# A change to a kernel

A Trainium2 kernel in raw Bass. Each change is traced through the code before it is run; then its result is given, and at the end why.

## The inputs

From the reference program:

~~~python
D_MODEL = 1024
BATCH = 1
SEQ = 512
DEPTH = 2
CHUNK = 64
NORM_EPS = 1e-6
L2_EPS = 1e-6
D_FF = 2816
MACARON_WEIGHT = 0.5
DN_HEADS = 4
DN_HEAD_DIM = 128
DN_WIDTH = DN_HEADS * DN_HEAD_DIM
CONV_K = 4
SWA_Q_HEADS = 8
SWA_KV_HEADS = 2
SWA_GROUP = SWA_Q_HEADS // SWA_KV_HEADS
SWA_HEAD_DIM = 64
SWA_Q_WIDTH = SWA_Q_HEADS * SWA_HEAD_DIM
SWA_KV_WIDTH = SWA_KV_HEADS * SWA_HEAD_DIM
SWA_WINDOW = 128
WINDOW_CHUNKS = SWA_WINDOW // CHUNK
ROPE_THETA = 10000.0
MIX_SPLIT_SIZES = (DN_WIDTH, DN_WIDTH, DN_WIDTH, DN_WIDTH, DN_HEADS, DN_HEADS,
                   SWA_Q_WIDTH, SWA_KV_WIDTH, SWA_KV_WIDTH, D_MODEL, D_MODEL)
MIX_IN_WIDTH = sum(MIX_SPLIT_SIZES)
kernel_name = "hybrid_gdn_swa_macaron_block"
_drawn_inputs = setup_inputs
def setup_inputs(seed: int = 0) -> dict:
    key = jax.random.key(seed)
    ks = jax.random.split(key, 24)
    f32 = jnp.float32
    def dense(k, fan_in, fan_out):
        return jax.random.normal(k, (DEPTH, fan_in, fan_out), f32) * fan_in ** -0.5
    def gain(k, n):
        return 1.0 + 0.02 * jax.random.normal(k, (DEPTH, n), f32)
    dt = jnp.exp(jax.random.uniform(ks[10], (DEPTH, DN_HEADS), f32, math.log(1e-3), math.log(1e-1)))
    return {
        "x": jax.random.normal(ks[0], (BATCH, SEQ, D_MODEL), f32),
        "ffn1_pre_norm": gain(ks[1], D_MODEL),
        "ffn1_w_in": dense(ks[2], D_MODEL, 2 * D_FF),
        "ffn1_w_out": dense(ks[3], D_FF, D_MODEL),
        "ffn1_post_norm": gain(ks[4], D_MODEL),
        "mix_pre_norm": gain(ks[5], D_MODEL),
        "mix_w_in": dense(ks[6], D_MODEL, MIX_IN_WIDTH),
        "dn_conv_w": jax.random.normal(ks[7], (DEPTH, CONV_K, 3 * DN_WIDTH), f32) * CONV_K ** -0.5,
        "dn_a_log": jnp.log(jax.random.uniform(ks[8], (DEPTH, DN_HEADS), f32, 1.0, 16.0)),
        "dn_dt_bias": dt + jnp.log(-jnp.expm1(-dt)),
        "dn_out_norm": gain(ks[9], DN_HEAD_DIM),
        "swa_sinks": jax.random.normal(ks[11], (DEPTH, SWA_Q_HEADS), f32),
        "w_branch_a": dense(ks[12], DN_WIDTH, D_MODEL),
        "w_branch_b": dense(ks[13], SWA_Q_WIDTH, D_MODEL),
        "mix_w_out": dense(ks[14], D_MODEL, D_MODEL),
        "mix_post_norm": gain(ks[15], D_MODEL),
        "ffn2_pre_norm": gain(ks[16], D_MODEL),
        "ffn2_w_in": dense(ks[17], D_MODEL, 2 * D_FF),
        "ffn2_w_out": dense(ks[18], D_FF, D_MODEL),
        "ffn2_post_norm": gain(ks[19], D_MODEL),
    }
def setup_inputs(seed=0):
    import zlib
    import numpy as np
    out = dict(_drawn_inputs(seed))
    spreads = {}
    factors = {'ffn1_post_norm': 2.955,
     'dn_out_norm': 8.839,
     'swa_sinks': 8.0,
     'ffn2_pre_norm': 4.145,
     'ffn2_post_norm': 16.281,
     'mix_post_norm': 3.0}
    for name, (base, spread) in spreads.items():
        noise = np.random.default_rng([zlib.crc32(name.encode()), seed]).standard_normal(out[name].shape)
        drawn = base * np.exp(spread * noise) if base else spread * noise
        out[name] = jnp.asarray(drawn.astype(out[name].dtype))
    for name, factor in factors.items():
        out[name] = (out[name] * factor).astype(out[name].dtype)
    return out
~~~

## The kernel

This version passes the check below. Parts that the changes do not touch are left out, as marked.

~~~python
import concourse.bass as bass
from concourse import mybir
from contextlib import ExitStack
DEPTH, SEQ, D, FF = 2, 512, 1024, 2816
P = 128
KT = D // P
FT = FF // P
TT = SEQ // P
CH = 64
NCH = SEQ // CH
H = 4
EPS = 1e-6
DK_SCALE = float(P) ** -0.5
SWA_SCALE = float(CH) ** -0.5
RING = 4
RAWS = 2
A_CHUNKS = (FT // 2) * (KT // 2)
B_CHUNKS = FT
M_CHUNKS = 56
LAST = 4
LAYER_CHUNKS = 2 * (A_CHUNKS + B_CHUNKS) + M_CHUNKS
CHUNK_A = (0, A_CHUNKS + B_CHUNKS + M_CHUNKS)
CHUNK_M = A_CHUNKS + B_CHUNKS
M_UNITS = 36 * 4 + 4 * 2 + 8 * 4 + 8
LAYER_UNITS = 2 * (4 * A_CHUNKS + B_CHUNKS) + M_UNITS
UNIT_A = (0, 4 * A_CHUNKS + B_CHUNKS + M_UNITS)
UNIT_M = 4 * A_CHUNKS + B_CHUNKS
FFN_TILES, M_TILES = 2 * FT, 16
LAYER_TILES = 2 * FFN_TILES + M_TILES
TILE_A = (0, FFN_TILES + M_TILES)
TILE_M = FFN_TILES
HALVES = range(16, 20)
def ends(L, n):
    return L == DEPTH - 1 and n == 2
def m_unit(j):
    return UNIT_M + (4 * j if j < 16 else 64 + 2 * (j - 16) if j < 20 else 72 + 4 * (j - 20) if j < 48 else 184 + (j - 48))
G_PRE = (0, 16, 8)
C_CONV = 24
C_ONORM = 72
C_ALOG, C_DT, C_SINK = 73, 77, 81
C_BA = 85
NPAR = C_BA + 64
K_ID, K_ONE, K_TRI, K_STRICT, K_HEAD = (P * i for i in range(5))
# ... lines 44 to 46 left out
K_LEV = K_I8 + 8
LEVELS = (4, 5)
TOP = LEVELS[-1]
K_UP, K_BLK = K_LEV + 64 * len(LEVELS), K_LEV + 64 * len(LEVELS) + 64
NCONST = K_BLK + 64
SB = 16
def mix_steps():
    s = {j: [] for j in range(M_CHUNKS)}
    s[3] = [("evac", 0), ("evac", 1), ("ba",), ("evac", 2), ("evac", 3), ("conv", 0)]
    s[4] = [("bat",), ("gprep",), ("silu", 0), ("conv", 1)]
    s[5] = [("gsum",), ("conv", 2), ("silu", 1)]
    s[6] = [("conv", 3), ("silu", 2), ("decay", 0), ("decay", 1)]
    s[7] = [("evac", 4), ("evac", 5), ("evac", 6), ("evac", 7), ("silu", 3), ("off", 0), ("off", 1), ("conv", 4)]
    s[8] = [("ktr", 0), ("ktr", 1), ("conv", 5), ("silu", 4)]
    s[9] = [("ktr", 2), ("ktr", 3), ("knorm",), ("conv", 6), ("silu", 5)]
    s[10] = [("conv", 7), ("silu", 6), ("kk", 0), ("kk", 1)]
    s[11] = [("evac", 8), ("evac", 9), ("evac", 10), ("evac", 11), ("silu", 7), ("kk", 2), ("kk", 3), ("conv", 8)]
    s[12] = [("conv", 9), ("silu", 8)]
    s[13] = [("conv", 10), ("silu", 9)]
    s[14] = [("conv", 11), ("silu", 10), ("solve",)]
    s[15] = [("evac", 12), ("evac", 13), ("evac", 14), ("evac", 15), ("silu", 11), ("swap", 0), ("swap", 1)]
    s[16] = [("vtr", 0), ("swap", 2), ("rope", 0), ("rope", 1)]
    s[17] = [("vtr", 1), ("swap", 3), ("zb",), ("vtr", 2)]
    s[18] = [("qk", 0), ("qk", 1), ("rope", 2), ("rope", 3), ("vtr", 3)]
    s[19] = [("evac", 16), ("evac", 17), ("swap", 4), ("invp", 0, 4), ("invp", 1, 4), ("rope", 4)]
    s[20] = [("kmask",), ("vwin", 0), ("invd", 0, 4), ("qtr", 0), ("invd", 1, 4)]
    s[21] = [("invp", 0, 5), ("vwin", 1), ("invp", 1, 5), ("qtr", 1), ("qk", 2), ("amask",)]
    s[22] = [("invd", 0, 5), ("invd", 1, 5), ("sc", 0)]
    s[23] = [("evac", i) for i in range(18, 22)] + [("zcp",), ("vx", 0), ("vx", 1)]
    s[22].insert(0, ("qtr", 2))
    s[23].insert(4, ("qtr", 3))
    s[24] = [("zx", 0), ("zx", 1), ("lq",)]
    s[25] = [("qk", 3), ("wt", 0), ("wt", 1)]
    s[26] = [("wt", 2), ("wt", 3)]
    for n in range(NCH):
        if n:
            s[22 + n].append(("sc", n))
        s[23 + n].insert(0, ("scn", n))
        s[24 + n].append(("pt", n))
        s[25 + n].append(("pv", n))
    for t in range(TT):
        s[25 + 3 * t].append(("sv", t))
        s[26 + 3 * t].append(("so", t))
        s[27 + 3 * t].append(("on", t))
        s[28 + 3 * t].insert(0, ("onm", t))
        s[29 + 3 * t].append(("otr", t))
    for i in range(4):
        s[24 + i].append(("zsilu", i))
    for g in range(4):
# ... lines 96 to 105 left out
MIX_STEPS = mix_steps()
def banks_of(step):
    k, x = step[0], (step[1] if len(step) > 1 else 0)
    if k in ("ba", "bat", "gsum", "vwin", "sc", "qtr"):
        return (5,)
    if k == "vtr":
        return ((5, 4, 6, 7)[x],)
    if k in ("decay", "vx"):
        return (6 + x,)
    if k == "off":
        return (4 + x,)
    if k == "ktr":
        return ((6, 7, 4, 6)[x],)
    if k == "kk":
        return ((7, 4, 6, 5)[x],)
    if k == "qk":
        return ((2, 3, 7, 5)[x],)
    if k == "invp":
        return (4,) if x == 0 else (6,)
    if k == "zx":
        return (4,) if x == 0 else (7,)
    if k == "invd":
        return ((7, 4) if x == 0 else (6, 7))[:1 if step[2] == LEVELS[0] else 2]
    if k == "wt":
        return (7,) if x % 2 == 0 else (4,)
    if k == "pt":
        return (6,)
    if k == "pv":
        return (7,)
    if k in ("sv", "otr"):
        return (4,)
    if k == "so":
        return ((7,) if x else ()) + (6,) + ((4,) if x < TT - 1 else ())
    return ()
def count_uses():
    seen, use = {b: 0 for b in (2, 3, 4, 5, 6, 7)}, {}
    for j in range(M_CHUNKS):
        for step in MIX_STEPS[j]:
            for b in banks_of(step):
                use[step, b] = seen[b]
                seen[b] += 1
    return use, seen
USE, USES = count_uses()
def block_cols(v, lev, odd):
    s = 1 << lev
    names = " ".join("pabcd"[:len(v.shape) - 1])
    w = v.rearrange(f"{names} (n o s) -> {names} n o s", o=2, s=s)
    return w[:, :, odd, :] if len(v.shape) == 2 else w[:, :, :, odd, :]
def half_cols(v, lev):
    return v.rearrange("p (c n s) -> p c n s", c=8, s=1 << lev)
class Signal:
    def __init__(self, handle, per, grant=0):
        self.h, self.per, self.grant = handle, per, grant
    def at(self, layer, n):
        return layer * self.per + (n + self.grant)
def trunk(nc, wstream, xin, par, gpost, consts, rope, out):
    f32, f32r = mybir.dt.float32, mybir.dt.float32r
    ALU, ACT, AX = mybir.AluOpType, mybir.ActivationFunctionType, mybir.AxisListType
    ctx = ExitStack()
    with ctx:
# ... lines 166 to 168 left out
        def at(name, shape, off, dt=f32):
            return nc.alloc_sbuf_tensor_at(name, shape, dt, offset=base + int(off))
        X_AT, HHI_AT, HLO_AT = 0, 16 * kb, 60 * kb
# ... lines 172 to 179 left out
        tmp = at("tmp", [P, 6, SEQ], 184 * kb)
        junk = at("junk", [P, 2, D], 192 * kb, mybir.dt.bfloat16)
        gain = at("gain", [P, D], 144 * kb)
        free = [196 * kb]
        def small(name, cols, dt=f32):
            off = free[0]
            free[0] += -(-cols // 8) * 32
            return at(name, [P, cols], off, dt)
        con = small("con", NCONST)
# ... lines 189 to 209 left out
        Z = at("Z", [P, 16, CH], 48 * kb)
        S = at("S", [P, H, P], 48 * kb)
        vn = at("vn", [P, H, P], 50 * kb)
        Cs = at("Cs", [P, 16, CH], 52 * kb)
# ... lines 214 to 219 left out
        NN = at("NN", [P, 16, P], 60 * kb)
# ... lines 221 to 226 left out
        vwin = at("vwin", [P, NCH, P], 90.5 * kb)
# ... lines 228 to 240 left out
        ps = ctx.enter_context(nc.psum_tensor("ps", [P, 8 * SEQ], f32))
        def bank(b, lo=0, n=SEQ, p0=0, p1=P):
            return ps[p0:p1, b * SEQ + lo:b * SEQ + lo + n]
        x_home = nc.dram_tensor("x_home", [P, TT, D], f32).ap()
        dg_home = nc.dram_tensor("dg_home", [P, SB * (P + 1)], f32).ap()
        sol_home = nc.dram_tensor("sol_home", [16, 8, SB, SB], f32).ap()
        def sem(name, per, grant=0):
            return Signal(ctx.enter_context(nc.semaphore(name)), per, grant)
# ... lines 249 to 274 left out
        dve_link = sem("dve_link", DVE_LINKS)
# ... lines 276 to 287 left out
        silu_done = sem("silu_done", 12)
# ... lines 289 to 307 left out
        c_done = sem("c_done", 2 * len(LEVELS))
# ... lines 309 to 317 left out
        roped = sem("roped", 5)
# ... lines 319 to 337 left out
        def chunks(v):
            return v.rearrange("p (n c) -> p n c", c=CH)
        def attn_in(i):
            return sq[:, :, i, :] if i < 4 else chunks(sk[:, :])
        def swapped_at(i):
            return tmp[:, (2, 3, 4, 5, 2)[i], :]
        def column_tile(b, c):
            return bank(b, (c % 8) // 2 * CH, CH, CH * (c % 2), CH * (c % 2) + CH)
        def column_tiles(b, a):
            return bank(b, 0, 4 * CH, CH * a, CH * a + CH).rearrange("p (n c) -> p n c", c=CH)
        def every_other(v, i, a):
            return v[:, 8 * i:8 * i + 8, :].rearrange("p (n o) c -> p n o c", o=2)[:, :, a, :]
        def many(v, n):
            return v.rearrange("p (a c) -> p a c", a=1).to_broadcast([P, n, 64])
        def pc(layer, col, n=1):
            return prm[:, bass.ds(layer * NPAR + col, n)]
        def tile_pair(t):
            return ps[:, t * D:(t + 1) * D]
        def slot_of(t, half):
            return tmp[:, 2 * (t % 2) + half, :]
        def turned_at(h, k, lo=0, n=2 * P):
            return bank(4 * h + 2 * (k // 4) + k % 2, (k % 4) // 2 * 2 * P + lo, n)
        def stage_gain(st, L, k):
            return pc(L, G_PRE[st] + k)
        block = ctx.enter_context(nc.Block())
        @block.sync
        def _(sp):
            sp.dma_start(x[:, 0, :], xin[0]).then_inc(x_in[0].h, 16)
            sp.dma_start(prm[:, :], par).then_inc(par_in.h, 16)
            sp.dma_start(x[:, 1, :], xin[1]).then_inc(x_in[1].h, 16)
            sp.dma_start(con[:, 0:P], consts[:, 0:P]).then_inc(id_in.h, 16)
            for i in range(RAWS):
                sp.dma_start(raw[:, i, :], wstream[i]).then_inc(raw_ready[i].h, 16)
            for i in range(2, TT):
                sp.dma_start(x[:, i, :], xin[i]).then_inc(x_in[i].h, 16)
            sp.dma_start(con[:, P:NCONST], consts[:, P:NCONST]).then_inc(con_in.h, 16)
            sp.wait_ge(split_done.h, split_done.at(0, 1))
            sp.dma_start(raw[:, 0, :], wstream[2]).then_inc(raw_ready[2].h, 16)
            def load(L, c, s, cols=1024):
                s = (s + 3) % RING
                sp.wait_ge(split_done.h, split_done.at(L, c + 3 - RAWS + 1))
                sp.dma_start(raw[:, s % RAWS, 0:cols], wstream[L * LAYER_CHUNKS + (c + 3)][:, 0:cols]).then_inc(raw_ready[s].h, 16)
            def ffn(L, f):
                with sp.Fori(0, FT // 2) as it:
                    for s in range(4):
                        load(L, it * 4 + (CHUNK_A[f] + s), CHUNK_A[f] + s)
                for i in range(B_CHUNKS - 3 * ends(L, 2 * f)):
                    load(L, CHUNK_A[f] + A_CHUNKS + i, CHUNK_A[f] + A_CHUNKS + i)
# ... lines 386 to 414 left out
        def _(pe):
            pe.sem_inc(gemm_done.h, 16)
            def mm3(o, s, w, bhi, blo, first, last):
                lh, ll = whi[:, s, w * P:(w + 1) * P], wlo[:, s, w * P:(w + 1) * P]
                pe.matmul(o, lh, bhi, start=first, stop=False)
                pe.matmul(o, lh, blo, start=False, stop=False)
                return pe.matmul(o, ll, bhi, start=False, stop=last)
            def turn_tile(L, st, t, halves=(0, 1)):
                h, lo = t // 2, t % 2 * P
                for half in halves:
                    pe.wait_ge(xs_done.h, xs_done.at(L, 8 * (st - 1) + 2 * t + half + 1))
                    if t % 2 == 0 and half == 0 and (L or st):
                        pe.wait_ge(yg_done.h, yg_done.at(L, 8 * (st - 1) + 4 * h + 4))
                    for q in range(4):
                        last = pe.transpose(turned_at(h, 4 * half + q, lo, P), slot_of(t, half)[:, q * P:(q + 1) * P], ident)
                    last.then_inc(turned.h, 1)
# ... lines 431 to 452 left out
                def part(k, t):
                    s, tok = (c + k) % RING, slice(t * P, (t + 1) * P)
                    for half in range(2):
                        o, w = bank(2 * t + half), slice(half * SEQ, half * SEQ + SEQ)
                        if k == 0:
                            before(0, 2 * t + half)
                        pe.matmul(o, shi[:, k, tok], whi[:, s, w], start=k == 0, stop=False)
                        pe.matmul(o, shi[:, k, tok], wlo[:, s, w], start=False, stop=False)
                        last = pe.matmul(o, slo[:, k, tok], whi[:, s, w], start=False, stop=k == kn - 1)
                    return last
# ... lines 463 to 488 left out
            def chunk(L, c, s, outs, ks, bhi, blo, k0, kn, before=None):
                pe.wait_ge(split_done.h, split_done.at(L, c + 1))
                for m, o in enumerate(outs):
                    if before is not None:
                        before(m)
                    for i, k in enumerate(ks):
                        last = mm3(o, s, i * len(outs) + m, bhi[:, k, :], blo[:, k, :], k == k0, k == kn - 1)
                    last.then_inc(gemm_done.h, 1)
            def ffn(L, f):
                def group_in(it, odd):
                    for s in range(4):
                        def before(m, s=s):
                            if s == 0 and not (isinstance(it, int) and it == 1):
                                pe.wait_ge(tile_read.h, tile_read.at(L, it * 4 + (TILE_A[f] - 8 + m + 1)))
                        chunk(L, it * 4 + (CHUNK_A[f] + s), (CHUNK_A[f] + s) % RING, [bank(4 * odd + m) for m in range(4)],
                              (2 * s, 2 * s + 1), uhi, ulo, 0, KT, before)
                def before_out(k, b):
                    if b is None:
                        pe.wait_ge(h_lo.h, h_lo.at(L, f * FT + k + 1))
                    else:
                        pe.wait_ge(tile_read.h, tile_read.at(L, TILE_A[f] + (36 + b - 4 if b >= 4 else 40 + b) + 1))
# ... lines 510 to 516 left out
            def use(L, step, b):
                pe.wait_ge(misc_out[b].h, misc_out[b].at(L, USE[step, b]))
            def done(ins, b):
                ins.then_inc(misc[b].h, 1)
            def free_of_waits():
                pe.sem_inc(pe_begun.h, 1)
            def mixer(L):
                def got(step, b):
                    pe.wait_ge(misc_out[b].h, misc_out[b].at(L, USE[step, b] + 1))
                def half(v, a, i):
                    return v[CH * a:CH * a + CH, i, :]
                def do(step):
# ... lines 529 to 655 left out
                    elif k == "sc":
                        n = step[1]
                        lo, w = (CH * (n - 1), P) if n else (0, CH)
                        use(L, step, 5)
                        pe.wait_ge(roped.h, roped.at(L, 5))
                        free_of_waits()
                        for jp in range(2):
# ... lines 663 to 736 left out
                        def before(m, i=i, g0=g0):
                            if i == 0:
                                prev = (g0 + m - 4 if g0 <= 16 else 14 + m if g0 == 18 and m > 1 else 16 + m if g0 == 18 else g0 + m - 4)
                                pe.wait_ge(m_read.h, m_read.at(L, prev + 1))
                                if g0 == 18 and m > 1:
                                    pe.wait_ge(misc_out[m].h, misc_out[m].at(L, USES[m]))
# ... lines 743 to 746 left out
                        def before(m, grp=grp, i=i):
                            if i == 0 and grp == 0:
                                pe.wait_ge(m_read.h, m_read.at(L, 34 + m + 1))
                            elif i == 0:
                                pe.wait_ge(tile_read.h, tile_read.at(L, TILE_M + 4 * grp + m - 4 + 1))
                            if m == 0 and grp % 2 == 0:
                                pe.wait_ge(ys_lo.h, ys_lo.at(L, 4 * (grp // 2) + 2 * i + 2))
# ... lines 754 to 756 left out
                def before_out(k, b):
                    if b is None:
                        pe.wait_ge(mg_lo.h, mg_lo.at(L, k + 1))
                    elif b >= 4:
                        pe.wait_ge(misc_out[b].h, misc_out[b].at(L, USES[b]))
                    else:
                        pe.wait_ge(tile_read.h, tile_read.at(L, TILE_M + 12 + b + 1))
# ... lines 764 to 772 left out
        def _(act):
            def split(s, slot_free, cols=1024):
                act.wait_ge(raw_ready[s].h, slot_free[0])
                act.wait_ge(gemm_done.h, slot_free[1])
                act.activation(whi[:, s, 0:cols], raw[:, s % RAWS, 0:cols], ACT.Copy).then_inc(hi_done.h, 1)
            def turn(L, c4):
                return L * (LAYER_CHUNKS // RING * 16) + c4
            linked = [0]
            def link(L, ins):
                linked[0] += 1
                ins.then_inc(act_link.h, 1)
                act.wait_ge(act_link.h, act_link.at(L, linked[0]))
            squares = [0]
            def y_square(L, n, t, unit):
                if t < 3:
                    act.wait_ge(y_done.h, y_done.at(L, 3 * n + t + 1))
                else:
                    act.wait_ge(gemm_done.h, gemm_done.at(L, unit + LAST))
                if t:
                    act.wait_ge(ysq_done.h, ysq_done.at(L, 4 * n + t))
                act.activation(junk[:, 0, :], tile_pair(t), ACT.Square, accum_out=ssy[:, t:t + 1]).then_inc(ysq_done.h, 1)
            def x_square(L, st, t):
                if L or st:
                    act.wait_ge(x_new.h, x_new.at(L, 8 * (st - 1) + 2 * t + 2))
                else:
                    act.wait_ge(x_in[t].h, 16)
                if t:
                    act.wait_ge(xsq_done.h, xsq_done.at(L, 4 * (st - 1) + t))
                act.activation(junk[:, 1, :], x[:, t, :], ACT.Square, accum_out=ssx[:, t:t + 1]).then_inc(xsq_done.h, 1)
            def x_scale(L, st, t):
                act.wait_ge(rx_done.h, rx_done.at(L, 4 * (st - 1) + t + 1))
                if t >= 2:
                    act.wait_ge(turned.h, turned.at(L, 8 * (st - 1) + 2 * (t - 2) + 2))
                for half in range(2):
                    act.activation(slot_of(t, half), x[:, t, half * SEQ:(half + 1) * SEQ], ACT.Copy, scale=rx[:, t:t + 1]) \
                       .then_inc(xs_done.h, 1)
            def u_round(L, st, h):
                for k in range(KT):
                    act.wait_ge(turned.h, turned.at(L, 8 * (st - 1) + 4 * h + 3 + k // 4))
                    if k >= 2:
                        act.wait_ge(u_lo.h, u_lo.at(L, 16 * (st - 1) + 8 * h + k - 1))
                    act.activation(uhi[:, k, 2 * P * h:2 * P * h + 2 * P], turned_at(h, k), ACT.Copy, scale=stage_gain(st, L, k)) \
                       .then_inc(u_hi.h, 1)
            def next_split(L, c, q, unit):
                split((c + q) % RING, (turn(L, 16 * ((c + q) // RING + 1)), gemm_done.at(L, unit + q + 1)))
# ... lines 818 to 841 left out
            def group_out(L, f, it, odd):
                for i in range(2):
                    act.wait_ge(gemm_done.h, gemm_done.at(L, it * 16 + (UNIT_A[f] + 12 + 2 * i + 1)))
                    act.activation(tmp[:, 4 + i, :], bank(4 * odd + 2 * i), ACT.Tanh, scale=0.5).then_inc(ff_tanh.h, 1)
                for i in range(2):
                    act.wait_ge(tile_read.h, tile_read.at(L, it * 4 + (TILE_A[f] + 2 * i + 2)))
                    act.activation(hhi[:, bass.ds(it * 2 + i, 1), :].rearrange("p a s -> p (a s)") if not isinstance(it, int)
                                   else hhi[:, 2 * it + i, :], tmp[:, 2 + i, :], ACT.Copy, scale=0.5).then_inc(h_hi.h, 1)
            def ffn(L, f):
                def slot(it, s):
                    c = CHUNK_A[f] + s + 3
                    split(c % RING, (turn(L, it * 16 + 16 * (c // RING + 1)), gemm_done.at(L, it * 16 + (UNIT_A[f] + 4 * s))))
                def group(it, odd):
                    for s in range(4):
                        slot(it, s)
                    group_out(L, f, it, odd)
# ... lines 858 to 873 left out
            def mixer(L):
                def ready(step, b):
                    act.wait_ge(misc[b].h, misc[b].at(L, USE[step, b] + 1))
                def do(step):
# ... lines 878 to 896 left out
                    elif k == "conv":
# ... lines 898 to 900 left out
                        if i >= 2:
                            act.wait_ge(silu_done.h, silu_done.at(L, i - 1))
                        act.activation(tmp[:, 4 + i % 2, :], cv[:, h, 0:SEQ], ACT.Copy, scale=pc(L, C_CONV + 4 * i)).then_inc(tap0.h, 1)
                    elif k == "silu":
                        i = step[1]
                        act.wait_ge(conv_done.h, conv_done.at(L, i + 1))
                        act.activation(tmp[:, i % 2, :], tmp[:, 4 + i % 2, :], ACT.Tanh, scale=0.5).then_inc(c_tanh.h, 1)
                    elif k == "gprep":
                        act.activation(ealog[:, :], pc(L, C_ALOG, 4), ACT.Exp).then_inc(ea_done.h, 1)
# ... lines 910 to 928 left out
                        ready(step, 4 + i)
                        for dst in (NN, attnT):
                            for a in range(2):
                                src = bank(4 + i, 256 * a, 256, CH * a, CH * a + CH).rearrange("p (a c) -> p a c", c=CH)
                                last = act.activation(dst[0:CH, 8 * i + 4 * a:8 * i + 4 * a + 4, CH:P], src, ACT.Exp)
                        last.then_inc(misc_out[4 + i].h, 1)
                    elif k == "ktr":
                        t, b = step[1], banks_of(step)[0]
                        ready(step, b)
                        if t >= 2:
                            act.wait_ge(ssk_done.h, ssk_done.at(L, t - 1))
                        for h in range(H):
                            last = act.activation(tmp[:, 2 + t % 2, h * P:(h + 1) * P], bank(b, h * P, P), ACT.Square,
                                                  accum_out=ssk[:, 4 * t + h:4 * t + h + 1])
                        last.then_inc(ssk_done.h, 1)
                    elif k == "qtr":
                        t = step[1]
                        ready(step, 5)
                        if t == 0:
                            act.wait_ge(roped.h, roped.at(L, 5))
                        if t >= 2:
                            act.wait_ge(ssq_done.h, ssq_done.at(L, t - 1))
                        for h in range(H):
                            last = act.activation(tmp[:, 2 + t % 2, h * P:(h + 1) * P], bank(5, h * P, P), ACT.Square,
                                                  accum_out=ssq[:, 4 * t + h:4 * t + h + 1])
                        last.then_inc(ssq_done.h, 1)
                        act.wait_ge(ssq_done.h, ssq_done.at(L, t + 1))
                        act.sem_inc(misc_out[5].h, 1)
                    elif k == "vtr":
                        t, b = step[1], banks_of(step)[0]
                        ready(step, b)
                        act.wait_ge(rinv_done.h, rinv_done.at(L, 1))
                        for h in range(H):
                            last = act.activation(vtm[:, t, h, :], bank(b, h * P, P), ACT.Copy, scale=rinv[:, 4 * t + h:4 * t + h + 1])
                        last.then_inc(misc_out[b].h, 1)
                    elif k == "invp":
                        i, lev, b = step[1], step[2], banks_of(step)[0]
                        ready(step, b)
                        act.wait_ge(p_zero.h, p_zero.at(L, 2 * (lev - LEVELS[0]) + i + 1))
                        act.activation(block_cols(Pm[:, 8 * i:8 * i + 8, :], lev, 0), half_cols(bank(b, 0, 256), lev),
                                       ACT.Copy).then_inc(misc_out[b].h, 1)
                    elif k == "zcp":
                        for i in range(2):
                            for b in banks_of(("invd", i, TOP)):
                                act.wait_ge(misc_out[b].h, misc_out[b].at(L, USE[("invd", i, TOP), b] + 1))
                        act.wait_ge(zf_zero.h, zf_zero.at(L, 1))
                        act.activation(Zf[0:CH, :, 0:CH], Z[0:CH, :, :], ACT.Copy)
                        act.activation(Zf[CH:P, :, CH:P], Z[CH:P, :, :], ACT.Copy).then_inc(zf_copied.h, 1)
                    elif k == "swap":
                        i = step[1]
                        act.wait_ge(m_read.h, m_read.at(L, 12 + i + 1))
                        if 2 <= i < 4:
                            act.wait_ge(silu_done.h, silu_done.at(L, 9 + i))
                        elif i == 4:
                            act.wait_ge(roped.h, roped.at(L, 1))
                        for lo, hi in ((0, CH), (CH, 0)):
                            last = act.activation(chunks(swapped_at(i))[hi:hi + CH], attn_in(i)[lo:lo + CH], ACT.Copy)
                        last.then_inc(swapped.h, 1)
                    elif k == "kmask":
                        act.wait_ge(k_roped.h, k_roped.at(L, 1))
                        for a in range(2):
                            last = act.activation(skz[:, a, :], tmp[:, 0, :], ACT.Copy, scale=con[:, K_HEAD + a:K_HEAD + a + 1])
                        last.then_inc(roped.h, 1)
                    elif k == "vx":
                        i = step[1]
# ... lines 994 to 1057 left out
                    elif k == "zsilu":
                        i = step[1]
                        act.wait_ge(m_read.h, m_read.at(L, 18 + i + 1))
                        if i >= 2:
                            act.wait_ge(z_done.h, z_done.at(L, i - 1))
                        act.activation(tmp[:, i % 2, :], z[:, i, :], ACT.Tanh, scale=0.5).then_inc(z_tanh.h, 1)
                    elif k == "ybs":
                        t = step[1]
# ... lines 1066 to 1073 left out
                    elif k == "evac" and step[1] >= 46:
                        i = step[1] - 46
                        act.wait_ge(mg_done.h, mg_done.at(L, i + 1))
                        act.activation(uhi[:, i, :], tmp[:, i % 4, :], ACT.Copy, scale=0.5).then_inc(mg_hi.h, 1)
                for j in range(1, 48):
                    c = CHUNK_M + j + 3
# ... lines 1080 to 1086 left out
            def first_split(q):
                act.wait_ge(raw_ready[q].h, 16)
                if q >= RAWS:
                    act.wait_ge(split_done.h, split_done.at(0, q - RAWS + 1))
                act.activation(whi[:, q, :], raw[:, q % RAWS, :], ACT.Copy).then_inc(hi_done.h, 1)
# ... lines 1092 to 1113 left out
        def _(dve):
# ... lines 1115 to 1119 left out
            def link(L, ins):
                linked[0] += 1
                ins.then_inc(dve_link.h, 1)
                dve.wait_ge(dve_link.h, dve_link.at(L, linked[0]))
            def split(L, c, s, cols=1024):
                dve.wait_ge(hi_done.h, hi_done.at(L, c + 1))
                dve.tensor_tensor(wlo[:, s, 0:cols], raw[:, s % RAWS, 0:cols], whi[:, s, 0:cols].bitcast(f32), ALU.subtract) \
                   .then_inc(split_done.h, 1)
            def y_mean(L, n, t):
                w = 1.0 if n == 1 else 4.0
                dve.wait_ge(ysq_done.h, ysq_done.at(L, 4 * n + t + 1))
                dve.tensor_scalar(msy[:, t:t + 1], ssy[:, t:t + 1], w / D, w * EPS, ALU.mult, ALU.add).then_inc(msy_done.h, 1)
            def y_gain(L, n, t):
                if t == 0:
                    dve.wait_ge(g_in.h, g_in.at(L, 16 * (n + 1)))
                    if n == 1:
                        dve.wait_ge(mg_lo.h, mg_lo.at(L, 8))
                if t >= 2 and not ends(L, n):
                    dve.wait_ge(turned.h, turned.at(L, 8 * n + 2 * (t - 2) + 2))
                for half in range(2):
                    if t >= 2 and ends(L, n):
                        dve.wait_ge(x_new.h, x_new.at(L, 8 * n + 2 * (t - 2) + half + 1))
                    dve.tensor_tensor(slot_of(t, half), bank(2 * t + half), gain[:, half * SEQ:(half + 1) * SEQ], ALU.mult).then_inc(yg_done.h, 1)
            def x_add(L, n, t):
                dve.wait_ge(ry_done.h, ry_done.at(L, 4 * n + t + 1))
                if n == 1 and t == 0:
                    dve.wait_ge(x_back.h, x_back.at(L, 16))
                for half in range(2):
                    dve.wait_ge(yg_done.h, yg_done.at(L, 8 * n + 2 * t + half + 1))
                    xt = x[:, t, half * SEQ:(half + 1) * SEQ]
                    dve.scalar_tensor_tensor(xt, slot_of(t, half), ry[:, t:t + 1], xt, ALU.mult, ALU.add).then_inc(x_new.h, 1)
            def x_mean(L, st, t):
                dve.wait_ge(xsq_done.h, xsq_done.at(L, 4 * (st - 1) + t + 1))
                dve.tensor_scalar(msx[:, t:t + 1], ssx[:, t:t + 1], 1.0 / D, EPS, ALU.mult, ALU.add).then_inc(msx_done.h, 1)
            def u_rest(L, st, h):
                for k in range(KT):
                    c = slice(2 * P * h, 2 * P * h + 2 * P)
                    dve.wait_ge(u_hi.h, u_hi.at(L, 16 * (st - 1) + 8 * h + k + 1))
                    dve.scalar_tensor_tensor(ulo[:, k, c], turned_at(h, k), stage_gain(st, L, k), uhi[:, k, c].bitcast(f32), ALU.mult,
                                             ALU.subtract).then_inc(u_lo.h, 1)
# ... lines 1160 to 1189 left out
            def group_out(L, f, it, odd):
                for i in range(2):
                    dve.wait_ge(ff_tanh.h, ff_tanh.at(L, it * 2 + (f * FT + i + 1)))
                    dve.scalar_tensor_tensor(tmp[:, i, :], tmp[:, 4 + i, :], 1.0, bank(4 * odd + 2 * i), ALU.add, ALU.mult).then_inc(tile_read.h, 1)
                    dve.wait_ge(gemm_done.h, gemm_done.at(L, it * 16 + (UNIT_A[f] + 12 + 2 * i + 2)))
                    dve.wait_ge(tile_read.h, tile_read.at(L, it * 4 + (TILE_A[f] + 2 * i + 1)))
                    dve.tensor_tensor(tmp[:, 2 + i, :], tmp[:, i, :], bank(4 * odd + 2 * i + 1), ALU.mult).then_inc(tile_read.h, 1)
                for i in range(2):
                    dve.wait_ge(h_hi.h, h_hi.at(L, it * 2 + (f * FT + i + 1)))
# ... lines 1199 to 1204 left out
                def group(it, odd):
                    for s in range(4):
                        split(L, it * 4 + (CHUNK_A[f] + s + 3), (CHUNK_A[f] + s + 3) % RING)
                    group_out(L, f, it, odd)
# ... lines 1209 to 1225 left out
            def mixer(L):
                def ready(step, b):
                    dve.wait_ge(misc[b].h, misc[b].at(L, USE[step, b] + 1))
                def got(step, b):
                    dve.wait_ge(misc_out[b].h, misc_out[b].at(L, USE[step, b] + 1))
                def cols(v, lo, n, w, p0=0, p1=P):
                    return v[p0:p1, lo:lo + n].rearrange("p (a c) -> p a c", c=1).to_broadcast([p1 - p0, n, w])
                def do(step):
                    k = step[0]
                    if k == "ba":
                        ready(step, 5)
                        dve.tensor_copy(tmp[0:16, 2, :], bank(5, 0, SEQ, 0, 16)).then_inc(misc_out[5].h, 1)
                    elif k == "bat":
                        ready(step, 5)
# ... lines 1240 to 1258 left out
                    elif k == "evac" and step[1] >= 38:
# ... lines 1260 to 1269 left out
                        else:
                            i -= 46
                            if i == 4:
                                dve.wait_ge(mg_lo.h, mg_lo.at(L, 4))
                            dve.scalar_tensor_tensor(tmp[:, i % 4, :], gates[:, i, :], 1.0, bank(b), ALU.add, ALU.mult).then_inc(tile_read.h, 1)
                            if i % 4 == 3:
                                for q in range(i - 3, i + 1):
                                    dve.wait_ge(tile_read.h, tile_read.at(L, TILE_M + 8 + q + 1))
                                    dve.tensor_tensor(tmp[:, q % 4, :], tmp[:, q % 4, :], m1[q // 4][:, q % 4, :], ALU.add).then_inc(mg_done.h, 1)
                                for q in range(i - 3, i + 1):
                                    dve.wait_ge(mg_hi.h, mg_hi.at(L, q + 1))
# ... lines 1281 to 1292 left out
                    elif k == "silu":
# ... lines 1294 to 1300 left out
                        dve.scalar_tensor_tensor(dst, tmp[:, i % 2, :], 1.0, tmp[:, 4 + i % 2, :], ALU.add, ALU.mult) \
                           .then_inc(silu_done.h, 1)
                    elif k == "lq":
                        dve.wait_ge(ssq_done.h, ssq_done.at(L, 4))
                        dve.tensor_scalar(eqs[:, :], ssq[:, :], P * EPS, 4 * P * EPS * EPS, ALU.mult, ALU.add).then_inc(eq_done.h, 1)
                        dve.wait_ge(eq_done.h, eq_done.at(L, 1))
                    elif k == "knorm":
# ... lines 1308 to 1316 left out
                        dve.tensor_tensor(NN[:, :, 0:CH], NN[:, :, 0:CH], cols(wcol, 0, 16, CH), ALU.mult)
                        dve.tensor_tensor(NN[0:CH, :, CH:P], NN[0:CH, :, CH:P], cols(wcol, 0, 16, CH, 0, CH), ALU.mult).then_inc(n_masked.h, 1)
                    elif k == "amask":
                        keep = many(con[:, K_TRI64:K_TRI64 + 64], 16)
# ... lines 1321 to 1324 left out
                    elif k == "kk":
# ... lines 1326 to 1329 left out
                        dve.tensor_tensor(NN[0:CH, t4, :], NN[0:CH, t4, :], src[0:CH, :, :], ALU.mult)
                        dve.tensor_tensor(NN[CH:P, t4, 0:CH], NN[CH:P, t4, 0:CH], src[CH:P, :, CH:P], ALU.mult).then_inc(misc_out[b].h, 1)
                    elif k == "qk":
                        t, b = step[1], banks_of(step)[0]
                        ready(step, b)
                        if t == TT - 1:
                            dve.wait_ge(a_masked.h, a_masked.at(L, 1))
                        t4 = slice(4 * t, 4 * t + 4)
                        dve.tensor_tensor(attnT[:, t4, :], attnT[:, t4, :], bank(b).rearrange("p (a c) -> p a c", c=P), ALU.mult) \
                           .then_inc(misc_out[b].h, 1)
                    elif k == "zb":
                        dve.wait_ge(blk_in.h, blk_in.at(L, 16))
                        for i in range(2):
                            s8 = slice(8 * i, 8 * i + 8)
                            dve.tensor_tensor(Z[:, s8, :].rearrange("p c (b j) -> p c b j", j=SB),
                                              blk[:, s8, :].rearrange("p c (a j) -> p c a j", a=1).to_broadcast([P, 8, 4, SB]),
                                              many(con[:, K_BLK:K_BLK + 64], 8).rearrange("p c (b j) -> p c b j", j=SB), ALU.mult) \
                               .then_inc(z1_done.h, 1)
                        for i in range(2):
                            s8 = slice(8 * i, 8 * i + 8)
                            dve.wait_ge(z1_done.h, z1_done.at(L, i + 1))
                            dve.transpose(Zt[:, s8, :].rearrange("p c j -> p (c j)"), Z[:, s8, :].rearrange("p c j -> p (c j)")) \
                               .then_inc(zt_done.h, 1)
                    elif k == "solve":
                        dve.wait_ge(tri_in.h, tri_in.at(L, 16))
                        dve.wait_ge(sol_init.h, sol_init.at(L, 1))
                        X = sol[:, 0:SB * SB].rearrange("p (i j) -> p i j", j=SB)
                        for j in range(SB - 1, 0, -1):
                            n = SB - j
                            term = prod[:, 0:j * n].rearrange("p (i k) -> p i k", k=n)
                            link(L, dve.tensor_tensor(term, tri[:, 0:j, j:j + 1].to_broadcast([P, j, n]),
                                                      X[:, j:j + 1, j:SB].to_broadcast([P, j, n]), ALU.mult))
                            ins = dve.tensor_tensor(X[:, 0:j, j:SB], X[:, 0:j, j:SB], term, ALU.subtract)
                            if j > 1:
                                link(L, ins)
                            else:
                                ins.then_inc(sol_done.h, 1)
                    elif k == "invd":
# ... lines 1368 to 1376 left out
                        for odd, v, b in zip((1, 0), (Z, Zt), bs):
                            p1 = CH if v is Zt and lev == TOP else P
                            part = block_cols(v[0:p1, s8, :], lev, odd)
                            dve.tensor_tensor(part, part, half_cols(bank(b, 0, 256, 0, p1), lev), ALU.subtract).then_inc(misc_out[b].h, 1)
                        if lev == LEVELS[0]:
                            got(step, bs[0])
# ... lines 1383 to 1394 left out
                    elif k == "rope":
                        i = step[1]
                        dve.wait_ge(rope_in.h, rope_in.at(L, 16))
                        if i == 0:
                            dve.wait_ge(silu_done.h, silu_done.at(L, 12))
                        elif i >= 2:
                            dve.wait_ge(roped.h, roped.at(L, i - 1))
                        dve.wait_ge(m_read.h, m_read.at(L, 12 + i + 1))
                        dve.tensor_tensor(chunks(tmp[:, i % 2, :]), attn_in(i), chunks(rcs[:, 0, :]), ALU.mult)
                        dve.wait_ge(swapped.h, swapped.at(L, i + 1))
                        link(L, dve.tensor_tensor(swapped_at(i), swapped_at(i), rcs[:, 1, :], ALU.mult))
                        if i < 4:
                            dve.tensor_tensor(attn_in(i), chunks(swapped_at(i)), chunks(tmp[:, i % 2, :]), ALU.add).then_inc(roped.h, 1)
                        else:
                            dve.tensor_tensor(tmp[:, 0, :], swapped_at(i), tmp[:, 0, :], ALU.add).then_inc(k_roped.h, 1)
                    elif k == "sc":
                        n = step[1]
# ... lines 1412 to 1468 left out
                    elif k == "zsilu":
                        i = step[1]
                        dve.wait_ge(z_tanh.h, z_tanh.at(L, i + 1))
                        dve.scalar_tensor_tensor(z[:, i, :], tmp[:, i % 2, :], 1.0, z[:, i, :], ALU.add, ALU.mult).then_inc(z_done.h, 1)
                    elif k == "ybs":
                        t = step[1]
# ... lines 1475 to 1510 left out
        def _(pool):
# ... lines 1512 to 1515 left out
            def y_power(L, n, t):
                pool.wait_ge(msy_done.h, msy_done.at(L, 4 * n + t + 1))
                pool.tensor_tensor(ry[:, t:t + 1], msy[:, t:t + 1], neghalf[:, 0:1], ALU.pow).then_inc(ry_done.h, 1)
            def x_power(L, st, t):
                pool.wait_ge(msx_done.h, msx_done.at(L, 4 * (st - 1) + t + 1))
                pool.tensor_tensor(rx[:, t:t + 1], msx[:, t:t + 1], neghalf[:, 0:1], ALU.pow).then_inc(rx_done.h, 1)
            def boundary(L, n):
                if ends(L, n):
                    for t in range(TT):
                        y_power(L, n, t)
                    return
                L1, st = (L, n + 1) if n < 2 else (L + 1, 0)
                for what, t in ((y_power, 0), (y_power, 1), (x_power, 0), (x_power, 1), (y_power, 2), (y_power, 3), (x_power, 2), (x_power, 3)):
                    if what is y_power:
                        y_power(L, n, t)
                    else:
                        x_power(L1, st, t)
            def load_gain(L, n):
                pool.dma_start(gain[:, :], gpost[3 * L + n]).then_inc(g_in.h, 16)
            def mixer(L):
                def do(step):
                    k = step[0]
                    if k == "knorm":
                        pool.wait_ge(msk_done.h, msk_done.at(L, 1))
                        pool.tensor_tensor(rinv[:, :], msk[:, :], half[:, :], ALU.pow).then_inc(rinv_done.h, 1)
                    elif k == "zcp":
                        for i in range(2):
                            for b in banks_of(("invd", i, TOP)):
                                pool.wait_ge(misc_out[b].h, misc_out[b].at(L, USE[("invd", i, TOP), b] + 1))
                        pool.memset(Zf[:, :, 0:CH], 0.0).then_inc(zf_zero.h, 1)
                    elif k == "on":
                        t = step[1]
                        pool.wait_ge(mo_done.h, mo_done.at(L, t + 1))
                        pool.tensor_tensor(ro[:, 4 * t:4 * t + 4], mo[:, 4 * t:4 * t + 4], neghalf[:, :], ALU.pow).then_inc(ro_done.h, 1)
                    elif k == "solve":
                        pool.memset(sol[:, :], 0.0).then_inc(pool_link.h, 1)
                        pool.wait_ge(pool_link.h, pool_link.at(L, 1))
                        pool.memset(sol[:, :].rearrange("p (i k) -> p i k", k=SB + 1)[:, :, 0:1], 1.0).then_inc(sol_init.h, 1)
                    elif k == "invp":
                        i, lev = step[1], step[2]
                        s8 = slice(8 * i, 8 * i + 8)
                        if lev == LEVELS[0]:
                            if i == 0:
                                pool.wait_ge(z1_done.h, z1_done.at(L, 2))
                        else:
                            last = ("invp", i, lev - 1)
                            b = banks_of(last)[0]
                            pool.wait_ge(misc[b].h, misc[b].at(L, USE[last, b] + 1))
                        pool.tensor_tensor(Cs[:, s8, :], NN[:, s8, 0:CH], many(con[:, K_LEV + 64 * (lev - LEVELS[0]):][:, 0:64], 8),
                                           ALU.mult).then_inc(c_done.h, 1)
                        if lev > LEVELS[0]:
                            used = ("invd", i, lev - 1)
                            pool.wait_ge(misc[banks_of(used)[0]].h, misc[banks_of(used)[0]].at(L, USE[used, banks_of(used)[0]] + 1))
                            pool.sem_inc(pool_begun.h, 1)
                        pool.memset(Pm[:, s8, :], 0.0).then_inc(p_zero.h, 1)
                pool.wait_ge(u_lo.h, u_lo.at(L, 16))
                pool.sem_inc(pool_begun.h, 1)
                pool.dma_start(x_home[:, 0:2, :], x[:, 0:2, :]).then_inc(x_out.h, 16)
                pool.memset(cv[:, :, 0:3], 0.0).then_inc(pad_zero.h, 1)
                pool.memset(attnT[:, :, 0:CH], 0.0).then_inc(a_zero.h, 1)
                for j in range(M_CHUNKS):
                    for step in MIX_STEPS[j]:
                        do(step)
                    if j == 4:
                        pool.wait_ge(gs_done.h, gs_done.at(L, 1))
                        pool.dma_start(x_home[:, 2:4, :], x[:, 2:4, :]).then_inc(x_out2.h, 16)
                    if j == 6:
                        pool.wait_ge(misc_out[6].h, misc_out[6].at(L, USE[("decay", 0), 6] + 1))
                        pool.dma_start(rcs[:, :, :], rope).then_inc(rope_in.h, 16)
                    if j == 47:
                        pool.wait_ge(mg_done.h, mg_done.at(L, 8))
                        pool.wait_ge(gemm_done.h, gemm_done.at(L, m_unit(44)))
                        pool.wait_ge(x_out.h, x_out.at(L, 16))
                        pool.wait_ge(x_out2.h, x_out2.at(L, 16))
                        pool.sem_inc(pool_begun.h, 1)
                        pool.dma_start(x[:, :, :], x_home).then_inc(x_back.h, 16)
                        pool.wait_ge(misc_out[4].h, misc_out[4].at(L, USE[("otr", TT - 1), 4] + 1))
                        load_gain(L, 1)
# ... lines 1594 to 1606 left out
DVE_LINKS = 100
ACT_LINKS = 2
POOL_LINKS = 1
def constants():
# ... lines 1611 to 1627 left out
    for n, lev in enumerate(LEVELS):
# ... lines 1629 to 1632 left out
    rope = np.stack([np.tile(np.cos(ang), (4, 1)), np.concatenate([-np.sin(ang)] * 2 + [np.sin(ang)] * 2)], 1)
# ... lines 1634 to 1641 left out
        def put(w, k, tiles):
            b = np.stack([w[P * kk:P * kk + P, t] for kk in k for t in tiles], 1)
            ws[c[0], :, :b.shape[1] * P] = b.reshape(P, -1)
            c[0] += 1
        def ffn(w_in, w_out):
            for g in range(FT // 2):
                tiles = [np.arange(o + P * (2 * g + i), o + P * (2 * g + i) + P) for i in range(2) for o in (0, FF)]
                for s in range(4):
                    put(w_in, (2 * s, 2 * s + 1), tiles)
            for k in range(FT):
                put(w_out, (k,), cols(0, 8))
        def cols(o, n):
            return [np.arange(o + P * m, o + P * m + P) for m in range(n)]
# ... lines 1655 to 1675 left out
        conv = a["dn_conv_w"][l]
# ... lines 1677 to 1689 left out
def kernel(**inputs):
# ... lines 1691 to 1696 left out
    con, rope = constants()
# ... lines 1698 to 1700 left out
    for name, v in (("wstream", ws), ("x", x), ("par", par), ("gp", gp), ("con", con), ("rope", rope)):
        arrays[f"in_{name}_dram"] = v
        args.append(nc.dram_tensor(f"in_{name}_dram", v.shape, _mybir.dt.from_np(v.dtype), kind="ExternalInput").ap())
    args.append(nc.dram_tensor("out_0_dram", (TT, P, D), _mybir.dt.float32, kind="ExternalOutput").ap())
# ... lines 1705 to 1709 left out
~~~

## The check

Each version is built for the chip and then run in the instruction-level simulator with its race detector on. The run must end, and the outputs must be finite and agree with the reference within bounds. A version can fail by a data race, a semaphore race, a deadlock, NaN or inf, wrong values, a read of memory that it has not written, or a refusal by the build. The simulator fills memory that was never written with NaN and refuses most reads of bytes that still belong to an earlier tile.

## Change 1, to the kernel above

~~~diff
--- before.py
+++ after.py
@@ -63,18 +63,18 @@
     s[11] = [("evac", 8), ("evac", 9), ("evac", 10), ("evac", 11), ("silu", 7), ("kk", 2), ("kk", 3), ("conv", 8)]
     s[12] = [("conv", 9), ("silu", 8)]
     s[13] = [("conv", 10), ("silu", 9)]
-    s[14] = [("conv", 11), ("silu", 10), ("solve",)]
+    s[14] = [("conv", 11), ("silu", 10), ("solve",), ("cmask",)]
     s[15] = [("evac", 12), ("evac", 13), ("evac", 14), ("evac", 15), ("silu", 11), ("swap", 0), ("swap", 1)]
     s[16] = [("vtr", 0), ("swap", 2), ("rope", 0), ("rope", 1)]
     s[17] = [("vtr", 1), ("swap", 3), ("zb",), ("vtr", 2)]
-    s[18] = [("qk", 0), ("qk", 1), ("rope", 2), ("rope", 3), ("vtr", 3)]
-    s[19] = [("evac", 16), ("evac", 17), ("swap", 4), ("invp", 0, 4), ("invp", 1, 4), ("rope", 4)]
-    s[20] = [("kmask",), ("vwin", 0), ("invd", 0, 4), ("qtr", 0), ("invd", 1, 4)]
+    s[18] = [("qk", 0), ("qk", 1), ("rope", 2), ("rope", 3)]
+    s[19] = [("evac", 16), ("evac", 17), ("swap", 4), ("invp", 0, 4), ("vtr", 3), ("invp", 1, 4), ("rope", 4)]
+    s[20] = [("vwin", 0), ("invd", 0, 4), ("qtr", 0), ("kmask",), ("invd", 1, 4)]
     s[21] = [("invp", 0, 5), ("vwin", 1), ("invp", 1, 5), ("qtr", 1), ("qk", 2), ("amask",)]
     s[22] = [("invd", 0, 5), ("invd", 1, 5), ("sc", 0)]
     s[23] = [("evac", i) for i in range(18, 22)] + [("zcp",), ("vx", 0), ("vx", 1)]
-    s[22].insert(0, ("qtr", 2))
-    s[23].insert(4, ("qtr", 3))
+    s[22].insert(1, ("qtr", 2))
+    s[23].insert(0, ("qtr", 3))
     s[24] = [("zx", 0), ("zx", 1), ("lq",)]
     s[25] = [("qk", 3), ("wt", 0), ("wt", 1)]
     s[26] = [("wt", 2), ("wt", 3)]
@@ -945,11 +945,11 @@
                         t = step[1]
                         ready(step, 5)
                         if t == 0:
-                            act.wait_ge(roped.h, roped.at(L, 5))
+                            act.wait_ge(roped.h, roped.at(L, 4))
                         if t >= 2:
                             act.wait_ge(ssq_done.h, ssq_done.at(L, t - 1))
                         for h in range(H):
-                            last = act.activation(tmp[:, 2 + t % 2, h * P:(h + 1) * P], bank(5, h * P, P), ACT.Square,
+                            last = act.activation(tmp[:, 4 + t % 2, h * P:(h + 1) * P], bank(5, h * P, P), ACT.Square,
                                                   accum_out=ssq[:, 4 * t + h:4 * t + h + 1])
                         last.then_inc(ssq_done.h, 1)
                         act.wait_ge(ssq_done.h, ssq_done.at(L, t + 1))
@@ -1345,8 +1345,6 @@
                                               blk[:, s8, :].rearrange("p c (a j) -> p c a j", a=1).to_broadcast([P, 8, 4, SB]),
                                               many(con[:, K_BLK:K_BLK + 64], 8).rearrange("p c (b j) -> p c b j", j=SB), ALU.mult) \
                                .then_inc(z1_done.h, 1)
-                        for i in range(2):
-                            s8 = slice(8 * i, 8 * i + 8)
                             dve.wait_ge(z1_done.h, z1_done.at(L, i + 1))
                             dve.transpose(Zt[:, s8, :].rearrange("p c j -> p (c j)"), Z[:, s8, :].rearrange("p c j -> p (c j)")) \
                                .then_inc(zt_done.h, 1)
@@ -1533,6 +1531,10 @@
             def load_gain(L, n):
                 pool.dma_start(gain[:, :], gpost[3 * L + n]).then_inc(g_in.h, 16)
             def mixer(L):
+                def level_mask(i, lev):
+                    s8 = slice(8 * i, 8 * i + 8)
+                    pool.tensor_tensor(Cs[:, s8, :], NN[:, s8, 0:CH], many(con[:, K_LEV + 64 * (lev - LEVELS[0]):][:, 0:64], 8),
+                                       ALU.mult).then_inc(c_done.h, 1)
                 def do(step):
                     k = step[0]
                     if k == "knorm":
@@ -1551,6 +1553,10 @@
                         pool.memset(sol[:, :], 0.0).then_inc(pool_link.h, 1)
                         pool.wait_ge(pool_link.h, pool_link.at(L, 1))
                         pool.memset(sol[:, :].rearrange("p (i k) -> p i k", k=SB + 1)[:, :, 0:1], 1.0).then_inc(sol_init.h, 1)
+                    elif k == "cmask":
+                        pool.wait_ge(silu_done.h, silu_done.at(L, 11))
+                        for i in range(2):
+                            level_mask(i, LEVELS[0])
                     elif k == "invp":
                         i, lev = step[1], step[2]
                         s8 = slice(8 * i, 8 * i + 8)
@@ -1561,9 +1567,7 @@
                             last = ("invp", i, lev - 1)
                             b = banks_of(last)[0]
                             pool.wait_ge(misc[b].h, misc[b].at(L, USE[last, b] + 1))
-                        pool.tensor_tensor(Cs[:, s8, :], NN[:, s8, 0:CH], many(con[:, K_LEV + 64 * (lev - LEVELS[0]):][:, 0:64], 8),
-                                           ALU.mult).then_inc(c_done.h, 1)
-                        if lev > LEVELS[0]:
+                            level_mask(i, lev)
                             used = ("invd", i, lev - 1)
                             pool.wait_ge(misc[banks_of(used)[0]].h, misc[banks_of(used)[0]].at(L, USE[used, banks_of(used)[0]] + 1))
                             pool.sem_inc(pool_begun.h, 1)
~~~

### Trace

1. The hunks, in order.
- `mix_steps`: adds `("cmask",)` at s[14]; moves vtr 3 (bank 7) to s[19] between the two level-4 invp steps; puts kmask after qtr 0; puts qtr 2 after invd(0,5); puts qtr 3 ahead of evac 18..21.
- ACT qtr: waits for `roped` 4 instead of 5; scratch moves from tmp[2..3] to tmp[4..5].
- DVE zb: the two loops become one (Z, Zt, `z1_done`, `zt_done`).
- Pool: new `level_mask` (reads NN and con, writes Cs, increments `c_done`), called by cmask after a `silu_done` 11 wait.
- Pool invp: level 4 no longer writes Cs; level 5 calls `level_mask`.

2. The lists after the edits. s[22] starts as [invd(0,5), invd(1,5), sc 0]; `insert(1, ...)` gives [invd(0,5), qtr 2, invd(1,5), sc 0]. s[23] gets qtr 3 at index 0, and the loop with n=0 then inserts scn 0 before it: [scn 0, qtr 3, evac 18..21, zcp, vx 0, vx 1, ..., sc 1, ...]. Bank 5 is therefore used as vwin 0, qtr 0, vwin 1, qtr 1, qtr 2, sc 0, qtr 3, sc 1, as before. `count_uses` rebuilds USE from the same lists. cmask gets `()` from `banks_of`, so it shifts no count.

3. Does vtr 3 disturb bank order? Bank 7 has kk 0, then vtr 3, then invd(0,4), then qk 2 in both versions. Bank 4 carries invp(0,4), and bank 6 carries vtr 2 then invp(1,4). Each bank's sequence is unchanged, and so are the waits computed from USE.

4. Can vtr 3 behind invp(0,4) close a cycle? ACT invp(0,4) needs `misc[4]` and `p_zero` 1. Pool gives `p_zero` after `z1_done` 2, which DVE makes at s[17]. That zb needs blk from the solve, not vtr 3. Pool cmask needs silu 10, also earlier. DVE s[18] holds qk 0, qk 1 and rope 2, 3; rope 2 and 3 need swap 2 and 3, ahead of s[19] on ACT. No edge returns to vtr 3.

5. Could the source of vtr 3 be overwritten now? The old Pool path wrote Cs and Pm after `z1_done` 2 alone, with no printed edge from vtr 2 or 3, so these buffers offer no new conflict with v. The destinations of evac 16 and 17 are in left-out lines; nothing printed puts them on v.

6. The zb loop by hand. i=0: multiply Z[0:8], `z1_done` 1, wait 1, transpose to Zt[0:8], `zt_done` 1. i=1: multiply Z[8:16], `z1_done` 2, wait 2, transpose, `zt_done` 2. Each transpose still waits for its own half. Totals are 2 and 2. Pool waits for `z1_done` 2 before the first Pm memset. The halves do not overlap.

7. Counts for `c_done`. cmask gives 1 and 2 for halves 0 and 1 at level 4; invp(0,5) gives 3 and invp(1,5) gives 4. The order matches the former one and `2 * len(LEVELS)` = 4. At level 5, Cs is rewritten only after `misc` reports PE's level-4 invp of that half, because the call sits in the else branch after that wait. `s8` is defined before the branch, and the Pm memset stays outside it.

8. Is NN final when cmask reads it? Last printed writers of its first 64 columns are kk 2 and kk 3 on DVE at s[11], after knorm. silu 10 at s[14] follows them on DVE, and its completion makes `silu_done` 11. The Trainium skill describes Vector as a strict FIFO whose held next operation starts after the earlier one drains; its warning is about a dependent Vector read with no semaphore. Here the consumer is on Pool and waits for the increment of a later Vector instruction. amask and qk write attnT, not NN. Other con columns, of the same load, were used by DVE earlier, in gprep. NN is ready.

9. Is Cs free at that moment? It spans 16*64*4 = 4 KiB, 52 to 56 KiB. Z, S and vn end at 52, and NN starts at 60. The earlier FFN's hhi (16 to 60 KiB) is finished. The likely tenant is cv, whose address is left out. If it lies there, conv 11 is its last reader. s[14] puts conv 11 ahead of silu 10, so on DVE the taps of conv 11 precede the increment to 11; ACT's tap0 is input to those taps. `silu_done` 11 is thus enough although silu 11 comes later, since silu reads tmp only. Whether tri, prod or blk lies in Cs is not shown.

10. Does the Pool wait stall anything? Solve's two memsets and `sol_init` precede cmask, so the DVE solve is not starved. silu 10 precedes solve on DVE. `silu_done` rises only from DVE, by 12 per layer, so value 11 has one meaning. Operands are SBUF only, as Pool requires, and same-partition, so the eight cores need no join.

11. Is tmp[4..5] free for qtr? Swaps 2 and 3 put data in tmp[4] and tmp[5]; rope 2 and 3 read them and increment `roped` to 3 and 4. qtr 0 waits for 4, so both are consumed. Rope 4 uses tmp[2] and tmp[0], which qtr no longer touches. kmask still makes `roped` 5 after `k_roped` 1. qtr 2 waits for `ssq_done` 1 before reusing tmp[4].

12. zsilu uses tmp[0..1], from s[24] on. PE sc still waits for `roped` 5 before skz. The scratch of sc 0 near qtr 2 and 3 is in left-out lines; a use of tmp[4..5] there would be a conflict, but none is shown.

13. Does kmask's move drop an order on vwin 0 or evac? ACT used to pass the `k_roped` wait before vwin 0. vwin starts at 90.5 KiB; its writer and the address of rcs are left out, so this stays unsettled. invd is on DVE, after rope 4. qtr 3 before evac 18 needs sc 0's release of bank 5, with sc 0 ahead on ACT. The evac steps need PE products and the qk releases of banks 2 and 3, none needing qtr 3 to be later.

14. Weighing. No printed line yields a certain fault. The riskiest new access is Pool's early write of Cs at 52 KiB, closed by `pool.wait_ge(silu_done.h, silu_done.at(L, 11))` together with conv 11 before silu 10 in s[14]. Residual risk is a data race through an unseen overlap: tmp[4..5] with sc, or vwin with rcs. The forecast is a pass.

Verdict before the run: it passes the check (chance of passing: 77 in 100).

### Result

The version passed the check. It also gave the right result on a Trainium2 chip.

## Why change 1 passed

A near version failed with a data race:

~~~text
RaceCondition: Single-core race (core 0)
WRITE(junk_58) without proper synchronization with prior op READ(tmp_57) which is DVE instruction #337, but this WRITE is only synchronized with DVE instructions through #334.
Prior Instruction I-14131 : DVE TensorTensor wait:S[dve_link]>=58 out=[dt.float32@sq_114_set+128:[[2048, 128], [256, 8], [1, 64]]] in=[dt.float32@tmp_57_set+2048:[[3072, 128], [1, 512]], dt.float32@tmp_57_set:[[3072, 128], [1, 512]]] op=AluOpType.add  update:S[roped]++1
[cut]
~~~

From that version to this one:

~~~diff
--- before.py
+++ after.py
@@ -945,8 +945,10 @@
                         t = step[1]
                         ready(step, 5)
+                        if t == 0:
+                            act.wait_ge(roped.h, roped.at(L, 4))
                         if t >= 2:
                             act.wait_ge(ssq_done.h, ssq_done.at(L, t - 1))
                         for h in range(H):
-                            last = act.activation(junk[:, t % 2, h * P:(h + 1) * P], bank(5, h * P, P), ACT.Square,
+                            last = act.activation(tmp[:, 4 + t % 2, h * P:(h + 1) * P], bank(5, h * P, P), ACT.Square,
                                                   accum_out=ssq[:, 4 * t + h:4 * t + h + 1])
                         last.then_inc(ssq_done.h, 1)
~~~

The easiest place to break is the scratch of `qtr`. `tmp` starts at 184 KiB with six 2 KiB slots, so `tmp[:, 4]` and `tmp[:, 5]` fill 192 to 196 KiB, exactly the 4 KiB of `junk`. `swapped_at(2)` and `swapped_at(3)` are those two slots, and rope 2 and 3 read them on DVE. In the changed kernel `act.wait_ge(roped.h, roped.at(L, 4))` stands before the first square. Rope 0 to 3 each increment `roped` once, so 4 means both slots have been read. Rope 4 uses slots 2 and 0, so 5 is not needed.

The near version wrote `junk[:, t % 2, ...]` with no `roped` wait. Its message names the reader: an add into `sq` at +128 (64 per `i`, so `i` = 2), with inputs at +2048 (slot 4 of 512 elements) and slot 0, and `update:S[roped]++1`. That is rope 2's last operation. The part of the message that is shown gives no id for the writer; likely it is `qtr` 0, in `junk[:, 0]`. ACT was ordered only through DVE #334, short of #337. The rule, a write must be ordered after another engine's read of the same bytes, comes from the message; the overlap comes from the code's offsets.

The trace in hindsight. The forecast was right. Step 11 decided it: swaps 2 and 3 fill slots 4 and 5, and `roped` 4 shows both consumed. It did not note that `junk` covers the same bytes, which the near version exposed. Step 14 ranked the early Cs write as the greatest risk; the near run points to the scratch of `qtr` instead. Steps 5, 9, 12 and 13 rested on left-out lines: the destinations of evac 16 and 17, the address of `cv`, the scratch of `sc`, and `vwin` against `rcs`. The pass settles, for the simulator, that none of these gives a reported race; the right result on the chip is separate evidence and does not prove each order.

To carry over. When scratch moves to another buffer, compute the byte ranges of every alias of it (here `junk` and `tmp[4..5]`), then check that the new writer waits for a semaphore count that includes the last read by another engine.
